# A change to a kernel

A Trainium2 kernel in raw Bass. Each change is traced through the code before it is run; then its result is given, and at the end why.

## The inputs

From the reference program:

~~~python
D_MODEL = 1024
BATCH = 1
SEQ = 512
DEPTH = 1
GRID_W = 64
CTX_LEN = 256
EPS = 1e-6
MLA_HEADS = 8
MLA_NOPE = 64
MLA_ROPE = 32
MLA_V_HEAD = 64
MLA_Q_LORA = 384
MLA_KV_LORA = 256
MLA_WIDTH = MLA_HEADS * MLA_V_HEAD
MLA_SCALE = (MLA_NOPE + MLA_ROPE) ** -0.5
ROPE_AXIS_DIM = MLA_ROPE // 2
ROPE_THETA = 10000.0
Q_BLOCK = 128
GLA_HEADS = 4
GLA_HEAD_K = 128
GLA_HEAD_V = 128
GLA_KEY = GLA_HEADS * GLA_HEAD_K
GLA_VALUE = GLA_HEADS * GLA_HEAD_V
GLA_QSCALE = GLA_HEAD_K ** -0.5
GATE_RANK = 16
GATE_NORM = 16.0
GLA_CHUNK = 64
D_FF = 2816
CONV_W = 3
IN_SPLITS = (MLA_Q_LORA, MLA_KV_LORA, MLA_ROPE, GLA_KEY, GLA_KEY, GLA_VALUE, GLA_VALUE, 2 * GATE_RANK, 2 * D_MODEL)
IN_COLS = sum(IN_SPLITS)
DEPTH_2 = 4
N_MIXERS = 3
N_A = (DEPTH_2 + 2) // 3
N_B = (DEPTH_2 + 1) // 3
N_C = DEPTH_2 // 3
D_RNN = 1280
A_HEADS = 16
A_HEAD_DIM = D_RNN // A_HEADS
A_CONV = 4
LRU_C = 8.0
D_SGU = D_MODEL
SGU_CHUNK = 128
SGU_GROUPS = 8
SGU_GROUP_DIM = D_SGU // SGU_GROUPS
C_CONV = 3
def setup_inputs(seed=0):
    out = dict(first_inputs(seed))
    for name, value in second_inputs(seed + 1).items():
        if name != "x":
            out[name + "_2"] = value
    return out
def setup_inputs(seed=0):
    import zlib
    import numpy as np
    out = dict(_drawn_inputs(seed))
    spreads = {}
    factors = {'b_ada': 2.752,
     'norm1_g': 3.047,
     'q_norm_g': 8.0,
     'kv_norm_g': 7.597,
     'gla_b_decay': 6.361,
     'gla_norm_g': 6.332,
     'conv_b': 39.556,
     'a_gate_a_b_2': 3.757,
     'norm2_g': 7.045}
    for name, (base, spread) in spreads.items():
        noise = np.random.default_rng([zlib.crc32(name.encode()), seed]).standard_normal(out[name].shape)
        drawn = base * np.exp(spread * noise) if base else spread * noise
        out[name] = jnp.asarray(drawn.astype(out[name].dtype))
    for name, factor in factors.items():
        out[name] = (out[name] * factor).astype(out[name].dtype)
    return out
~~~

## The kernel

This version passes the check below. Parts that the changes do not touch are left out, as marked.

~~~python
from contextlib import ExitStack
import numpy as np
import concourse.bass as bass
from concourse import mybir
F32 = mybir.dt.float32
F32R = mybir.dt.float32r
ALU = mybir.AluOpType
ACT = mybir.ActivationFunctionType
AX = mybir.AxisListType
P = 128
D = 1024
KT = D // P
# ... lines 13 to 18 left out
SLOTS = 4
BANKS = 4
TP = 8
LAYERS = 4
RT = 1280 // P
# ... lines 24 to 68 left out
    at, n = {part: OUT_AHEAD + i for i, part in enumerate(AHEAD)}, OUT_KVNORM + 2
    for name, i, count in gla_order():
        at[name, i] = n
# ... lines 72 to 99 left out
GROUP = 4
def unit_of(u):
    group, head, part = u // GROUP, u // 2 % 2, u % 2
# ... lines 103 to 105 left out
OUT_MERGE = OUT_ATT + 2 * UNITS
OUT_MIX = OUT_MERGE + 4 * KT
# ... lines 108 to 123 left out
def build(nc, io, names, upto=None, start_x=False):
    n_panels = io["weights"].shape[0]
    with ExitStack() as whole:
        def sem(name):
            return whole.enter_context(nc.semaphore(name))
        def sb(name, shape, dt=F32):
            return whole.enter_context(nc.sbuf_tensor(name, shape, dt))
        x = sb("x", [P, KT, T])
        h_hi = sb("h_hi", [P, KT, T], F32R)
        h_lo = sb("h_lo", [P, KT, T], F32R)
        w_raw = sb("w_raw", [P, SLOTS, TP * P])
        w_hi = sb("w_hi", [P, SLOTS, TP * P], F32R)
        w_lo = sb("w_lo", [P, SLOTS, TP * P], F32R)
        table = sb("table", [P, names["width"]])
        ones = sb("ones", [P, P])
# ... lines 139 to 141 left out
        square_sum, root, rstd = (norms[:, 2 + i, :] for i in range(3))
# ... lines 143 to 145 left out
        def col(name, i=0):
            return table[:, names[name] + i:names[name] + i + 1]
# ... lines 148 to 162 left out
        M = memory
        acc = whole.enter_context(nc.psum_tensor("acc", [P, BANKS, T], F32))
        stat = whole.enter_context(nc.psum_tensor("stat", [P, T], F32))
        side = whole.enter_context(nc.psum_tensor("side", [P, 3, T], F32))
        raw_in = [sem(f"raw_in{s}") for s in range(SLOTS)]
        hi_made = sem("hi_made")
        panel_made = sem("panel_made")
        panel_used = sem("panel_used")
        out_made = sem("out_made")
        out_taken = [sem(f"out_taken{b}") for b in range(BANKS)]
        const_in = sem("const_in")
        x_in = sem("x_in")
        squared = sem("squared")
        h_hi_made = sem("h_hi_made")
        summed = sem("summed")
# ... lines 178 to 183 stand in the diff
        rec_cl_exp = sem("rec_cl_exp")
        rec_cl_ln = sem("rec_cl_ln")
        rec_cl_made = sem("rec_cl_made")
        rec_tap = sem("rec_tap")
        rec_conv = sem("rec_conv")
        rec_hi_made = sem("rec_hi_made")
# ... lines 190 to 235 left out
        PE_NORMS = 0 if start_x else 2
# ... lines 237 to 243 left out
        def wait_made(eng, o, turn=None):
            eng.wait_ge(out_made, turn.value(o + 1) if turn else o + 1)
        def wait_taken(eng, o, turn=None):
# ... lines 247 to 256 left out
        with ExitStack() as first:
            def fb(name, shape, dt=F32):
                return first.enter_context(nc.sbuf_tensor(name, shape, dt))
# ... lines 260 to 271 left out
            with nc.sbuf_tensor("ada", [P, ADA_SLOTS, D], F32) as ada:
# ... lines 273 to 275 left out
            with ExitStack() as part:
                def fa(name, shape, dt=F32):
                    return part.enter_context(nc.sbuf_tensor(name, shape, dt))
                with ExitStack() as norm_part:
                    xc = norm_part.enter_context(nc.sbuf_tensor("xc", [P, KT, C], F32))
                    with nc.sbuf_tensor("ada_n", [P, 2, D], F32) as ada_n:
                        pass
                    norm_part.enter_context(nc.sbuf_tensor("ada_n_room", [P, 2, D], F32))
                    cvec = norm_part.enter_context(nc.sbuf_tensor("cvec", [P, D], F32))
                    norm_part.enter_context(nc.sbuf_tensor("mod_room", [P, D], F32))
                    mod_rows = norm_part.enter_context(nc.sbuf_tensor("mod_rows", [P, D], F32))
                    ada_more = norm_part.enter_context(nc.sbuf_tensor("ada_more", [P, ADA_FIRST - 2 - ADA_SLOTS, D], F32))
                with nc.sbuf_tensor("low_square", [P, QL * T + KVL * TC], F32) as low_square:
# ... lines 289 to 303 left out
                with nc.sbuf_tensor("zq_tail", [P, T], F32R) as zq_tail:
                    pass
                decay_w = fa("decay_w", [P, GH * P])
                with nc.sbuf_tensor("rope_q", [P, 2, T], F32) as rope_q:
# ... lines 308 to 313 left out
            with ExitStack() as part:
                om_hi = fa("om_hi", [P, 4, T], F32R)
                om_lo = fa("om_lo", [P, 4, T], F32R)
                with ExitStack() as att:
                    def ft(name, shape, dt=F32):
                        return att.enter_context(nc.sbuf_tensor(name, shape, dt))
# ... lines 320 to 322 left out
                    with nc.sbuf_tensor("kv_hi", [P, KVL, TC], F32R) as kv_hi:
# ... lines 324 to 434 left out
        def first_block_sp(sp, load_panel):
# ... lines 436 to 453 left out
            for n in range(SLOTS, 2 * SLOTS):
                sp.wait_ge(panel_made, n - SLOTS + 1)
                load_panel(sp, n % SLOTS, n)
            for i, m in enumerate(range(ADA_FIRST, 6 * KT)):
                load_ada(m)
                if i % 4 == 3:
# ... lines 460 to 466 stand in the diff
                for k in range(n):
                    slot, cols = next_tile()
                    if ready:
                        ready(k)
                    (ah, al), (bh, bl) = parts_a[k], parts_b[k]
                    mm(a[:, 0:wa], w_hi[:, slot, cols], ah, k == 0, False)
                    mm(a[:, 0:wa], w_hi[:, slot, cols], al, False, False)
                    mm(b[:, 0:wb], w_hi[:, slot, cols], bh, k == 0, False)
                    mm(b[:, 0:wb], w_hi[:, slot, cols], bl, False, False)
                    ia = mm(a[:, 0:wa], w_lo[:, slot, cols], ah, False, k == n - 1)
                    if k == n - 1:
                        ia.then_inc(out_made, 1)
                    ib = mm(b[:, 0:wb], w_lo[:, slot, cols], bh, False, k == n - 1)
                ib.then_inc(out_made, 1)
            h_parts = [(h_hi[:, k, :], h_lo[:, k, :]) for k in range(KT)]
# ... lines 482 to 490 left out
            def first_two():
                a, b = begin_out(), begin_out()
                pe.wait_ge(panel_made, 1)
                for k in range(KT + SECOND_LAG):
                    if k < KT:
                        cols = slice(P * k, P * k + P)
                        pe.wait_ge(h_lo_made, k + 1)
# ... lines 498 to 500 left out
                        if k == KT - 1:
                            ins.then_inc(out_made, 1)
                    j = k - SECOND_LAG
                    if j == 0:
                        pe.wait_ge(panel_made, 2)
                    if j >= 0:
                        cols = slice(P * j, P * j + P)
                        ins = mm(b, w_hi[:, 1, cols], h_hi[:, j, :], j == 0, False)
                        if j == KT - 1:
                            ins.then_inc(panel_used, 1)
                        mm(b, w_hi[:, 1, cols], h_lo[:, j, :], False, False)
                        ins = mm(b, w_lo[:, 1, cols], h_hi[:, j, :], False, j == KT - 1)
                ins.then_inc(out_made, 1)
                tile[0] += 2 * TP
            pe.wait_ge(silu_made, 1)
            for j in range(KT):
                ada_block(j)
                if j == 1:
                    pe.wait_ge(summed, KT)
                    pe.matmul(stat[:, :], ones[:, :], square_sum[:, :], start=True, stop=True).then_inc(first_stat, 1)
# ... lines 521 to 526 left out
            pe.wait_ge(root_made, 1)
            for k in range(KT):
                pe.wait_ge(squared, KT + k + 1)
                pe.matmul(stat[:, 0:C], ones[:, :], ctx_squares[:, k, :], start=(k == 0), stop=(k == KT - 1)).then_inc(summed, 1)
            for _ in range(QL - 2 + len(AHEAD)):
                project(h_parts)
            pe.wait_ge(h_lo_made, 2 * KT)
# ... lines 534 to 537 left out
            for k in range(KT):
# ... lines 539 to 542 left out
                for tb in range(KB):
# ... lines 544 to 548 left out
                    if k == KT - 1 and tb < 4:
                        ins.then_inc(out_made, 1)
# ... lines 551 to 553 left out
            def token_sums(tiles, n, at):
# ... lines 555 to 559 left out
                ins.then_inc(out_made, 1)
# ... lines 561 to 563 left out
            def gla_part(name, i):
# ... lines 565 to 569 left out
                if name == "gate":
# ... lines 571 to 575 left out
                    for c0, c1 in ((0, T), (T, TC)):
                        out = begin_out()
                        pe.matmul(out[:, 0:c1 - c0], decay_w[rows, P * h:P * h + P], glow[rows, c0:c1], start=True,
                                  stop=True).then_inc(out_made, 1)
                if name == "turned":
# ... lines 581 to 583 left out
                    for b0, b1 in ((0, 4), (4, KB)):
# ... lines 585 to 587 left out
                        ins.then_inc(out_made, 1)
# ... lines 589 to 612 left out
                if name == "sum":
# ... lines 614 to 617 left out
                    ins.then_inc(out_made, 1)
                if name == "spread":
                    pe.wait_ge(head_diag, i + 1)
                    out = begin_out()
                    pe.matmul(out[:, :], ones[:, :], square[:, i % 2, :], start=True, stop=True).then_inc(out_made, 1)
                if name == "keys":
                    pe.wait_ge(key_diag, 1)
                    for c0, c1 in ((0, T), (T, TC)):
                        out = begin_out()
                        pe.matmul(out[:, 0:c1 - c0], ones[:, :], key_spread[:, c0:c1], start=True, stop=True)\
                          .then_inc(out_made, 1)
# ... lines 629 to 664 left out
            for tb in range(KB):
# ... lines 666 to 672 left out
                ins.then_inc(out_made, 1)
            def scores(u):
                assert turn.out == out_scores(u)
                h, qb = unit_of(u)
                for c0, c1 in ((0, T), (T, TC)):
                    out = begin_out()
                    pe.matmul(out[:, 0:c1 - c0], q_t[0:QK, h, P * qb:P * qb + P], k_t[0:QK, h, c0:c1],
                              start=True, stop=True).then_inc(out_made, 1)
# ... lines 681 to 711 left out
            for u in range(UNITS):
# ... lines 713 to 716 left out
                if u == UNITS - 1:
                    project(h_parts)
                turn_probs(u)
            project(h_parts)
            values(UNITS // GROUP - 1, range(KB))
            assert turn.out == OUT_MERGE + 2
            for m in range(KT):
                if m:
                    project(h_parts)
                    project(h_parts)
                project([(om_hi[:, k, :], om_lo[:, k, :]) for k in range(4)],
                        (lambda k: pe.wait_ge(om_lo_made, k + 1)) if m == 0 else None)
                project([(og_hi[:, k, :], og_lo[:, k, :]) for k in range(4)],
                        (lambda k: pe.wait_ge(og_lo_made, k + 1)) if m == 0 else None)
# ... lines 731 to 741 stand in the diff
                    project([(ff_hi[:, group % 2, k, :], ff_lo[:, group % 2, k, :]) for k in range(n)],
                            (lambda k: pe.wait_ge(ff_lo_made, FF1_GROUPS[group][k] + 1)) if m == 0 else None)
            up(0)
            up(1)
            down(0)
            up(2)
            down(1)
            down(2)
            assert turn.out == FIRST_OUTS and tile[0] % TP == 0
        def first_block_act(act, feed):
# ... lines 752 to 767 left out
            def sq(k, norm, src):
                if norm != 1 and KT * norm + k >= 2:
                    act.wait_ge(summed, KT * norm + k - 1)
                w = sums(norm)
                act.activation(squares(norm, k), src[:, k, 0:w], ACT.Square).then_inc(squared, 1)
            def root_of(norm):
                if norm == 0:
                    act.wait_ge(first_stat, 1)
                elif norm == 1:
                    act.wait_ge(summed, 2 * KT)
                else:
                    act.wait_ge(stat_made, norm + 1 - PE_NORMS)
                if norm:
                    act.wait_ge(rstd_made, norm)
                w = sums(norm)
                act.activation(root[:, 0:w], stat[:, 0:w], ACT.Sqrt, bias=col("eps"), scale=1.0 / D).then_inc(root_made, 1)
# ... lines 784 to 792 left out
            act.wait_ge(rstd_made, 1)
            for k in range(KT):
                act.wait_ge(n_scaled_made, k + 1)
                act.activation(h_hi[:, k, :], x[:, k, :], ACT.Copy).then_inc(h_hi_made, 1)
# ... lines 797 to 802 left out
            def take_root(o, out, n, count):
                wait_made(act, o)
                act.activation(out, bank(o)[:, 0:P * n:P], ACT.Sqrt, bias=col("eps"), scale=1.0 / count).then_inc(out_taken[o % BANKS], 1)
# ... lines 806 to 833 left out
            act.wait_ge(h_lo_made, 2 * KT)
# ... lines 835 to 851 left out
            def gate_logs(u):
# ... lines 853 to 861 left out
                act.activation(ln[:, :], ln[:, :], ACT.Ln, bias=col("one")).then_inc(gla_ln, 1)
# ... lines 863 to 865 left out
            def sum_decays(u):
# ... lines 867 to 875 left out
                act.activation(ke[:, :], b_cum[:, 0:T], ACT.Exp, scale=-1.0 / GATE_NORM).then_inc(gla_e, 1)
            def head_square(h):
# ... lines 878 to 880 left out
                act.activation(square[:, h % 2, :], side[:, h % 2, :], ACT.Square).then_inc(gla_sq, 1)
# ... lines 882 to 903 left out
            for u in range(GLA_STEPS):
# ... lines 905 to 923 left out
                if u == GLA_STEPS - 3:
                    for k in range(QL):
                        act.activation(zq_hi[k], z_q[:, k, :], ACT.Copy, scale=col("q_norm", k)).then_inc(lr_hi, 1)
# ... lines 927 to 956 left out
            def exps(u):
# ... lines 958 to 961 left out
                for i, (c0, c1) in enumerate(((0, T), (T, TC))):
                    act.activation(prob[:, u % 2, c0:c1], bank(o + i)[:, 0:c1 - c0], ACT.Exp, scale=score_scale[:, 0, qb:qb + 1],
                                   bias=att_stat[:, u % 2, 1:2], accum_out=att_stat[:, u % 2, 2 + i:3 + i])\
                       .then_inc(out_taken[(o + i) % BANKS], 1)
            def pair_high(pair):
                act.wait_ge(att_o, pair + 1)
                act.activation(om_hi[:, pair, :], side[:, pair % 2, :], ACT.Copy).then_inc(om_hi_made, 1)
            exps(0)
            for u in range(UNITS):
# ... lines 971 to 977 left out
                act.activation(low_blocks[:, :, cols], side[:, 2, :].rearrange("p (b q) -> p b q", b=4), ACT.Copy)
                act.activation(high_blocks[:, :, cols], stat[:, 0:2 * P].rearrange("p (b q) -> p b q", b=2),
# ... lines 980 to 983 left out
            act.activation(rec_cl[:, 0, :], table[:, names["a_lambda"]:names["a_lambda"] + 2 * RT],
                           ACT.Exp, scale=-1.0).then_inc(rec_cl_exp, 1)
            act.wait_ge(rec_cl_exp, 1)
            act.activation(rec_cl[:, 1, :], rec_cl[:, 0, :], ACT.Ln, bias=col("one")).then_inc(rec_cl_ln, 1)
# ... lines 988 to 990 left out
                    act.wait_ge(mg_lo_made, m - 1)
                take(o, gate_m[:, m % 2, :], func=ACT.Sigmoid)
                take(o + 1, gate_g[:, m % 2, :], func=ACT.Sigmoid)
                act.wait_ge(mg_made, m + 1)
                act.activation(mg_hi[:, m, :], gate_m[:, m % 2, :], ACT.Copy).then_inc(mg_hi_made, 1)
# ... lines 996 to 1002 stand in the diff
            def high(group, i):
                j = FF1_GROUPS[group][i]
                wait_taken(act, out_ff_up(group) + 2 * i + 1)
                act.activation(ff_hi[:, group % 2, i, :], spare_bank[j % 2], ACT.Copy).then_inc(ff_hi_made, 1)
            def up(group):
# ... lines 1008 to 1016 left out
            for k in range(KT):
                wait_taken(act, o + k)
                act.wait_ge(summed, KT * NORM0 + k - 1)
                act.activation(spare_bank[k % 2], x[:, k, :], ACT.Square, scale=col("final1", k)).then_inc(squared, 1)
                if k:
                    act.wait_ge(own_summed, k)
                act.activation(side[:, 0, :], x[:, k, :], ACT.Square).then_inc(own_squared, 1)
# ... lines 1024 to 1026 left out
                act.activation(h_hi[:, k, :], x[:, k, :], ACT.Copy, scale=gain2[:, KT + k:KT + k + 1]).then_inc(h_hi_made, 1)
        last_of = [slice(CHUNK - 1, CHUNK), slice(0, 1)]
        def first_block_dve(dve, feed, feed_low):
# ... lines 1030 to 1037 left out
            def own(ins, s, count):
                ins.then_inc(s, 1)
                dve.wait_ge(s, count)
            def add_up(k, norm):
                w = sums(norm)
                dve.wait_ge(squared, KT * norm + k + 1)
                if k == 0:
                    if norm > PE_NORMS:
                        dve.wait_ge(stat_made, norm - PE_NORMS)
                    dve.tensor_copy(square_sum[:, 0:w], squares(norm, k)).then_inc(summed, 1)
                else:
                    dve.wait_ge(summed, KT * norm + k)
                    dve.tensor_tensor(square_sum[:, 0:w], squares(norm, k), square_sum[:, 0:w], ALU.add)\
                       .then_inc(summed, 1)
            def rstd_of(norm):
                w = sums(norm)
                dve.wait_ge(root_made, norm + 1)
                own(dve.reciprocal(rstd[:, 0:w] if norm < PE_NORMS else side[:, 0, :], root[:, 0:w]), rstd_made, norm + 1)
            def normed(norm, src, k):
                own(dve.tensor_tensor(src[:, k, :], src[:, k, :], rstd[:, 0:sums(norm)], ALU.mult), normed_made, KT * norm + k + 1)
            def modulated(n0, src, hi, lo, s):
                for k in range(KT + 1):
# ... lines 1060 to 1062 left out
                    if k:
                        dve.wait_ge(h_hi_made, n0 + k)
                        dve.tensor_tensor(lo[:, k - 1, :], src[:, k - 1, :], hi[:, k - 1, :].bitcast(F32),
                                          ALU.subtract).then_inc(h_lo_made, 1)
# ... lines 1067 to 1094 left out
            dve.wait_ge(h_lo_made, 2 * KT)
# ... lines 1096 to 1119 left out
            dve.tensor_copy(v_tok[:, 4, :], side[:, 1, :]).then_inc(side_taken, 1)
            dve.tensor_copy(v_tok[:, 5, :], side[:, 2, :]).then_inc(side_taken, 1)
# ... lines 1122 to 1290 left out
            for m in range(KT):
# ... lines 1292 to 1298 left out
                own(dve.tensor_tensor(gm, gm, gg, ALU.add), mg_made, m + 1)
                dve.wait_ge(mg_hi_made, m + 1)
                own(dve.tensor_tensor(mg_lo[:, m, :], gm, mg_hi[:, m, :].bitcast(F32), ALU.subtract), mg_lo_made, m + 1)
            dve.wait_ge(rec_cl_ln, 1)
            for i, scale in ((0, -16.0), (2, 8.0), (3, -8.0)):
                dve.tensor_scalar(rec_cl[:, i, :], rec_cl[:, 1, :], scale, None, ALU.mult).then_inc(rec_cl_made, 1)
            dve.wait_ge(x_in, 32 + 16 * KT)
            def gated_add(o, k, gate):
# ... lines 1307 to 1318 stand in the diff
                        dve.wait_ge(h_lo_made, 2 * KT + k - 1)
                    dve.scalar_tensor_tensor(out=spare_bank[k % 2], in0=x[:, k, :], scalar=gain2[:, k:k + 1], in1=side[:, 0, :],
                                             op0=ALU.mult, op1=ALU.mult).then_inc(n_scaled_made, 1)
                if k:
                    dve.wait_ge(h_hi_made, 2 * KT + k)
                    dve.scalar_tensor_tensor(out=h_lo[:, k - 1, :], in0=spare_bank[(k - 1) % 2], scalar=mod[:, 3 * KT + k - 1, 0:1],
                                             in1=h_hi[:, k - 1, :].bitcast(F32), op0=ALU.add, op1=ALU.subtract).then_inc(h_lo_made, 1)
            def grid(ap):
                return ap.rearrange("p (r c) -> p r c", r=GRID_H)
            def convolved(o, j):
                src, conv = grid(bank(o)), grid(ff_conv[:, j % 2, :])
                wait_made(dve, o)
                link(dve.tensor_scalar(conv, src, col("conv_w", FF1 * 4 + j), col("conv_b", j), ALU.mult, ALU.add))
# ... lines 1332 to 1361 left out
            def both_sums(k):
                scaled_sum, own_sum, own_square = square_sum[:, :], square[:, 0, :], side[:, 0, :]
                dve.wait_ge(squared, KT * NORM0 + k + 1)
                if k == 0:
                    dve.wait_ge(stat_made, NORM0 - PE_NORMS)
# ... lines 1367 to 1377 left out
                dve.scalar_tensor_tensor(out=h_lo[:, k, :], in0=x[:, k, :], scalar=gain2[:, KT + k:KT + k + 1],
                                         in1=h_hi[:, k, :].bitcast(F32), op0=ALU.mult, op1=ALU.subtract).then_inc(h_lo_made, 1)
# ... lines 1380 to 1395 left out
        def _(sp):
            sp.dma_start(table[:, :], io["table"]).then_inc(const_in, 16)
            sp.dma_start(ones[:, :], io["ones"]).then_inc(const_in, 16)
# ... lines 1399 to 1409 left out
            with sp.Fori(0, turns) as it:
                for slot in range(SLOTS):
                    sp.wait_ge(panel_made, it * SLOTS + (lead - SLOTS + slot + 1))
                    load_panel(sp, slot, it * SLOTS + (lead + slot))
            for n in range(lead + SLOTS * turns, n_panels):
                sp.wait_ge(panel_made, n - SLOTS + 1)
# ... lines 1416 to 1421 left out
        def _(pool):
            half = TP * P // 2
            def high(slot):
                pool.tensor_scalar(w_hi[:, slot, 0:half], w_raw[:, slot, 0:half], 1.0, 1.0, ALU.mult, ALU.mult)
                pool.tensor_scalar(w_hi[:, slot, half:], w_raw[:, slot, half:], 1.0, 1.0, ALU.mult, ALU.mult).then_inc(hi_made, 1)
            def low_then_high(slot, made, landed, used):
# ... lines 1428 to 1430 left out
                if used is not None:
                    pool.wait_ge(panel_used, used)
                pool.wait_ge(hi_made, made)
                pool.tensor_tensor(w_lo[:, slot, 0:half], w_raw[:, slot, 0:half], w_hi[:, slot, 0:half].bitcast(F32), ALU.subtract)
                pool.tensor_tensor(w_lo[:, slot, half:], w_raw[:, slot, half:], w_hi[:, slot, half:].bitcast(F32),
                                   ALU.subtract).then_inc(panel_made, 1)
# ... lines 1437 to 1451 left out
        def _(pe):
# ... lines 1453 to 1456 left out
            def next_tile():
                t = tile[0]
                tile[0] += 1
                slot = t // TP % SLOTS
                if t % TP == 0:
                    pe.wait_ge(panel_made, turn.value(t // TP + 1))
                    pending[0] = t >= TP
                return slot, slice(P * (t % TP), P * (t % TP) + P)
            def mm(out, lhs, rhs, start, stop, group=False):
                ins = pe.matmul(out, lhs, rhs, start=start, stop=stop, skip_group_check=group)
                if pending[0]:
                    ins.then_inc(panel_used, 1)
                    pending[0] = False
                return ins
            def skip_to_panel():
                while tile[0] % TP:
                    tile[0] += 1
            def begin_out():
                o = turn.out
                turn.out += 1
                if o >= BANKS:
                    v = o // BANKS
                    pe.wait_ge(out_taken[o % BANKS], turn.value(v, turn.rate // BANKS))
                return bank(o)
            def project(parts, ready=None):
                out = begin_out()
                for k, (hi, lo) in enumerate(parts):
                    slot, cols = next_tile()
                    if ready:
                        ready(k)
                    last = k == len(parts) - 1
                    mm(out, w_hi[:, slot, cols], hi, k == 0, False)
                    mm(out, w_hi[:, slot, cols], lo, False, False)
                    ins = mm(out, w_lo[:, slot, cols], hi, False, last)
                ins.then_inc(out_made, 1)
            h_parts = [(h_hi[:, k, :], h_lo[:, k, :]) for k in range(KT)]
            def down_in_two(parts, ready):
                outs = []
                for ks in (range(0, HALF), range(HALF, len(parts))):
                    for i in range(BANKS):
                        if ks[0] == 0:
                            outs.append(begin_out())
                        out = outs[i]
                        for k in ks:
                            slot, cols = next_tile()
# ... lines 1502 to 1505 left out
                            mm(out, w_hi[:, slot, cols], hi, k == 0, False)
                            mm(out, w_hi[:, slot, cols], lo, False, False)
                            ins = mm(out, w_lo[:, slot, cols], hi, False, last)
                        if last:
                            ins.then_inc(out_made, 1)
                for _ in range(BANKS, KT):
                    project(parts)
            def norm_sum(norm):
                pe.wait_ge(summed, KT * (norm + 1))
# ... lines 1515 to 1520 stand in the diff
                for half in range(2):
                    for m in range(HALF):
                        project(h_parts, ready_h(norm) if half == 0 and m == 0 else None)
                        if half == 0 and m == 0:
                            norm_sum(norm)
                            if inst == 0:
                                pe.wait_ge(own_summed, KT)
                                pe.matmul(side[:, 0, :], ones[:, :], square[:, 0, :], start=True, stop=True).then_inc(own_stat, 1)
                    for m in range(HALF * half, HALF * half + HALF):
                        for gate in range(2):
                            project([(M["rec_hi"][:, k, :], M["rec_lo"][:, k, :]) for k in BD[m]],
                                    lambda i, m=m: wait_taken(pe, rec_x_out(inst, BD[m][i])))
                    skip_to_panel()
                for m in range(RT):
                    project(h_parts)
                down_in_two([(M["rec_hi"][:, k, :], M["rec_lo"][:, k, :]) for k in range(RT)],
                            lambda k: wait_taken(pe, rec_y_out(inst, k)))
            def spatial(norm):
                for half in range(2):
                    outs = [begin_out() for _ in range(4)]
                    for k in range(KT):
# ... lines 1542 to 1544 left out
                        if half == 0:
                            pe.wait_ge(h_lo_made, KT * norm + k + 1 - H_SKIP)
# ... lines 1547 to 1549 left out
                        for tb in range(4):
# ... lines 1551 to 1554 left out
                            if k == KT - 1:
                                ins.then_inc(out_made, 1)
                    if half == 0:
                        pe.wait_ge(rstd_made, norm + 1)
# ... lines 1559 to 1563 left out
                for kind, g in SPATIAL_ORDER:
# ... lines 1565 to 1573 left out
                    ins.then_inc(out_made, 1)
# ... lines 1575 to 1585 left out
            def looped(parts):
                assert tile[0] % TP == 0
                with pe.Fori(0, 2) as it:
                    turn.it, turn.rate = it, SLOTS
                    for _ in range(SLOTS):
                        project(parts)
                turn.it = None
                turn.out += SLOTS
                tile[0] += SLOTS * TP
            def mlp(layer, norm):
                for j in range(8):
                    project(h_parts, ready_h(norm) if j == 0 else None)
                    if j == 0:
                        norm_sum(norm)
                for group in range(1, UG + 1):
                    if group < UG:
                        looped(h_parts)
                    pe.wait_ge(hid_lo_made, FF2 * layer + 8 * group)
                    half = (group - 1) % 2
# ... lines 1605 to 1611 stand in the diff
                (lambda n: recurrent(layer // 3, n), spatial, short_conv)[layer % 3](norm)
# ... lines 1613 to 1619 stand in the diff
                x_ready(k)
                if KT * norm + k >= 2:
                    act.wait_ge(summed, KT * norm + k - 1)
                act.activation(squares(norm, k), x[:, k, :], ACT.Square).then_inc(squared, 1)
                if gain is not None:
                    if k == 0 and h_free:
                        wait_made(act, h_free - 1)
                    act.activation(h_hi[:, k, :], x[:, k, :], ACT.Copy, scale=col(*gain_at(gain, k))).then_inc(h_hi_made, 1)
            def norm_root(norm):
                act.wait_ge(stat_made, norm + 1 - PE_NORMS)
                if norm:
                    act.wait_ge(rstd_made, norm)
                act.activation(root[:, :], stat[:, :], ACT.Sqrt, bias=col("eps_eps" if norm == NORM0 else "eps"), scale=1.0 / D)\
                   .then_inc(root_made, 1)
            def recurrent(inst, layer, norm):
# ... lines 1635 to 1641 left out
                def gates(o, m):
                    wait_made(act, o)
                    act.activation(M["rec_a"][:, m, :], bank(o), ACT.Sigmoid,
                                   bias=col("a_gate_a_b", RT * inst + m)).then_inc(out_taken[o % BANKS], 1)
                    wait_made(act, o + 1)
                    act.activation(bank(o + 1), bank(o + 1), ACT.Sigmoid,
                                   bias=col("a_gate_x_b", RT * inst + m)).then_inc(rec_ig, 1)
                def decays(done, gate_o):
                    for i in range(HALF + 1):
                        if i < HALF:
# ... lines 1652 to 1656 left out
                            act.activation(M["rec_u"][:, i, :], a, ACT.Tanh, scale=rec_cl[:, 2, m:m + 1]).then_inc(rec_tanh, 1)
                            act.activation(decay_square()[i], a, ACT.Exp, scale=rec_cl[:, 0, m:m + 1]).then_inc(rec_tanh, 1)
                        if i:
# ... lines 1660 to 1662 left out
                            act.activation(a, a, ACT.Exp, scale=rec_cl[:, 3, m:m + 1]).then_inc(rec_decay, 1)
                def roots(done, part):
                    for i in part:
                        act.wait_ge(rec_ratio, done + i + 1)
                        act.activation(s_at[i], M["rec_u"][:, i, :], ACT.Sqrt).then_inc(rec_sqrt, 1)
# ... lines 1668 to 1674 left out
                if inst == 0:
                    act.wait_ge(own_stat, 1)
                    act.activation(square[:, 1, :], side[:, 0, :], ACT.Sqrt, bias=col("eps"), scale=1.0 / D).then_inc(own_root, 1)
# ... lines 1678 to 1708 left out
            def spatial(layer, norm):
# ... lines 1710 to 1714 left out
                for half in range(2):
                    for tb in range(4):
                        wait_made(act, o)
                        act.activation(M["sgu_v"][:, tb, 512 * half:512 * half + 512], bank(o), ACT.Gelu_apprx_tanh,
                                       scale=M["sgu_stat"][:, 0, tb:tb + 1]).then_inc(out_taken[o % BANKS], 1)
# ... lines 1720 to 1727 left out
                act.activation(M["sgu_stat"][:, 2, :], M["sgu_stat"][:, 1, :], ACT.Sqrt, bias=col("eps"),
                               scale=1.0 / D).then_inc(sgu_root, 1)
# ... lines 1730 to 1762 left out
            def gain_at(gain, k):
                name, layer = gain
                return name, KT * layer + k
            if start_x:
                act.wait_ge(const_in, CONSTS)
                for k in range(KT):
                    feed(k, NORM0, ("norm_mix", 0), lambda k: act.wait_ge(x_in, 16 * KT), None)
            else:
                first_block_act(act, feed)
            norm = NORM0
            for layer in range(LAYERS)[:upto]:
                (lambda l, n: recurrent(l // 3, l, n), spatial, short_conv)[layer % 3](layer, norm)
                o = mix_down(layer)
                for k in range(KT):
                    feed(k, norm + 1, ("norm_mlp", layer), lambda k: wait_taken(act, o + k), o)
                mlp(layer, norm + 1)
                norm += 2
                o = mlp_down(layer)
# ... lines 1781 to 1787 stand in the diff
                dve.wait_ge(squared, KT * norm + k + 1)
                if k == 0:
                    if norm > PE_NORMS:
                        dve.wait_ge(stat_made, norm - PE_NORMS)
                    dve.tensor_copy(square_sum[:, :], squares(norm, k)).then_inc(summed, 1)
                else:
                    dve.wait_ge(summed, KT * norm + k)
                    dve.tensor_tensor(square_sum[:, :], squares(norm, k), square_sum[:, :], ALU.add).then_inc(summed, 1)
                return h
            def feed_low(k, norm, gain):
                name, layer = gain
                dve.wait_ge(h_hi_made, KT * norm + k + 1 - H_SKIP)
                dve.scalar_tensor_tensor(out=h_lo[:, k, :], in0=x[:, k, :], scalar=col(name, KT * layer + k),
                                         in1=h_hi[:, k, :].bitcast(F32), op0=ALU.mult, op1=ALU.subtract).then_inc(h_lo_made, 1)
            def norm_rstd(norm):
                dve.wait_ge(root_made, norm + 1)
                dve.reciprocal(rstd[:, :], root[:, :]).then_inc(rstd_made, 1)
                dve.wait_ge(rstd_made, norm + 1)
            def add_to_x(o, k, turn=None):
                wait_made(dve, o, turn)
                tile = x[:, k, :] if turn is None else x[:, bass.ds(turn.it * SLOTS + k, 1), :].rearrange("p a t -> p (a t)")
                dve.tensor_tensor(tile, bank(o), tile, ALU.add).then_inc(out_taken[o % BANKS], 1)
# ... lines 1810 to 1813 left out
            def recurrent(inst, layer, norm):
# ... lines 1815 to 1818 left out
                def scaled_bank(o, made_sem):
                    wait_made(dve, o)
                    dve.tensor_tensor(bank(o), bank(o), rstd[:, :], ALU.mult).then_inc(made_sem, 1)
                def convolved(o, m):
# ... lines 1823 to 1826 left out
                    for back in range(A_TAPS):
                        tap = w[A_TAPS - 1 - back]
                        dve.wait_ge(rec_tap, n0 + back + 1)
                        if back == 0:
                            dve.tensor_scalar(acc_, xr, tap, col("a_conv_b", first + m), ALU.mult, ALU.add).then_inc(rec_tap, 1)
# ... lines 1832 to 1862 left out
                def first_norm(i):
                    if i == 0:
                        dve.wait_ge(own_root, 1)
                        dve.reciprocal(square[:, 1, :], square[:, 1, :]).then_inc(own_rstd, 1)
# ... lines 1867 to 1934 left out
            def spatial(layer, norm):
# ... lines 1936 to 1942 left out
                dve.tensor_copy(M["sgu_stat"][:, 0, :], side[:, 0, 0:4]).then_inc(sgu_col_taken, 1)
                o += 8
                dve.wait_ge(sgu_root, 1)
                dve.reciprocal(M["sgu_stat"][:, 3, :], M["sgu_stat"][:, 2, :]).then_inc(sgu_norm, 1)
# ... lines 1947 to 1950 left out
                for kind, g in SPATIAL_ORDER:
                    if kind == "u":
                        wait_made(dve, o)
                        dve.tensor_tensor(M["sgu_u"][:, g, :], bank(o), rstd[:, :], ALU.mult).then_inc(out_taken[o % BANKS], 1)
# ... lines 1955 to 1973 left out
            def short_conv(layer, norm):
# ... lines 1975 to 1978 left out
                for m in range(KT):
# ... lines 1980 to 1984 left out
                    dve.tensor_tensor(g, bank(o), rstd[:, :], ALU.mult).then_inc(out_taken[o % BANKS], 1)
                    taken(o)
                    wait_made(dve, o + 1)
                    dve.tensor_tensor(xv, bank(o + 1), rstd[:, :], ALU.mult).then_inc(out_taken[(o + 1) % BANKS], 1)
# ... lines 1989 to 1999 left out
                    dve.tensor_tensor(b, bank(o + 2), rstd[:, :], ALU.mult).then_inc(out_taken[(o + 2) % BANKS], 1)
# ... lines 2001 to 2021 left out
            def mlp(layer, norm):
# ... lines 2023 to 2028 left out
                for group in range(1, UG + 1):
                    if group < UG:
# ... lines 2031 to 2035 left out
                        dve.wait_ge(hid_lo_made, FF2 * layer + 8 * (group + 1))
                        with dve.Fori(0, 2) as it:
                            turn.it = it
                            for k in range(SLOTS):
                                add_to_x(o + k, k, turn)
                        o += 8
# ... lines 2042 to 2054 stand in the diff
                for k in range(KT):
                    feed(k, NORM0)
                    feed_low(k, NORM0, ("norm_mix", 0))
            else:
                first_block_dve(dve, feed, feed_low)
            norm = NORM0
            for layer in range(LAYERS)[:upto]:
                o = (lambda l, n: recurrent(l // 3, l, n), spatial, short_conv)[layer % 3](layer, norm)
                assert o == mix_down(layer)
                add_and_feed(o, norm + 1, ("norm_mlp", layer))
                o = mlp(layer, norm + 1)
                assert o == mlp_down(layer)
# ... lines 2067 to 2075 stand in the diff
def packed(tiles):
    n = len(tiles)
    pad = -n % TP
    if pad:
        tiles = np.concatenate([tiles, np.zeros((pad, P, P), tiles.dtype)])
    return tiles.reshape(-1, TP, P, P).transpose(0, 2, 1, 3)
def moving(w, k0, kt, c0, cols):
    part = w[P * k0:P * (k0 + kt), c0:c0 + cols]
    return part.reshape(kt, P, cols // P, P).transpose(0, 2, 1, 3).reshape(-1, P, P)
def block_diagonal(gate_w, m, k):
    tile = np.zeros((P, P), gate_w.dtype)
# ... lines 2087 to 2135 left out
    return np.asarray(a).reshape(-1, P).T
def second_table(g):
    return {
        "norm_mix": features(g["norm_mix_g_2"]), "norm_mlp": features(g["norm_mlp_g_2"]),
        "last_g": features(g["final_norm_g_2"]), "a_conv_w": features(g["a_conv_w_2"]),
        "a_conv_b": features(g["a_conv_b_2"]), "a_gate_a_b": features(g["a_gate_a_b_2"]),
        "a_gate_x_b": features(g["a_gate_x_b_2"]), "a_lambda": features(g["a_lambda_2"]),
        "b_norm_g": features(g["b_norm_g_2"]), "c_conv_w": features(g["c_conv_w_2"]),
        "eps": np.full((P, 1), EPS, np.float32), "eps_eps": np.full((P, 1), EPS * EPS, np.float32), "one": np.ones((P, 1), np.float32),
    }
def second_constants(g):
    w_s, bias = g["b_w_s_2"][0], g["b_s_bias_2"][0]
    s = np.arange(P)
    return {
        "ones": np.ones((P, P), np.float32),
        "sgu_mask": (s[:, None] <= s[None, :]).astype(np.float32),
        "sgu_w": w_s.transpose(2, 0, 1), "sgu_bias": np.broadcast_to(bias[None], (P, SG, P)),
    }
def input_columns(w_in):
    sizes = {"q": 384, "kv": 256, "rope": ROPE, "gq": 512, "gk": 512, "gv": 512, "gr": 512, "glow": 32, "gates": 2 * D}
    out, at = {}, 0
# ... lines 2157 to 2161 left out
def first_block_panels(g):
    w = input_columns(g["w_in"][0])
    zero = np.zeros((D, 16), w["q"].dtype)
# ... lines 2165 to 2174 left out
    out.append(packed(np.concatenate([panels_by_column(uq, 0, QL, m) for m in range(HEADS)])))
    ukv = g["w_ukv"][0].reshape(KVL * P, HEADS, 2, 64)
    uk, uv = (ukv[:, :, i].reshape(KVL * P, HEADS * 64) for i in range(2))
    out.append(packed(np.concatenate([panels_by_column(uk, 0, KVL, m) for m in range(HEADS // 2)])))
# ... lines 2179 to 2181 left out
        out.append(packed(np.concatenate([panels_by_column(g[n][0], 0, 4, m) for n in ("w_br_mla", "w_br_gla")])))
# ... lines 2183 to 2196 left out
def ada_tile(w, m):
    if m < ADA_FIRST:
        pair, group = m // ADA_GROUPS, m % ADA_GROUPS
        part = w[2 * P * pair:2 * P * (pair + 1), T * group:T * (group + 1)]
# ... lines 2201 to 2212 left out
    same = s // CHUNK == c // CHUNK
# ... lines 2214 to 2217 left out
    tiles = lambda a: np.asarray(a).T.reshape(KT, P, -1).transpose(1, 0, 2)
# ... lines 2219 to 2232 left out
    columns = first_table(g) | second_table(g)
    names, width = {}, 0
    for name, part in columns.items():
# ... lines 2236 to 2249 left out
~~~

## The check

Each version is built for the chip and then run in the instruction-level simulator with its race detector on. The run must end, and the outputs must be finite and agree with the reference within bounds. A version can fail by a data race, a semaphore race, a deadlock, NaN or inf, wrong values, a read of memory that it has not written, or a refusal by the build. The simulator fills memory that was never written with NaN and refuses most reads of bytes that still belong to an earlier tile.

## Change 1, to the kernel above

~~~diff
--- before.py
+++ after.py
@@ -178,6 +178,7 @@
         h_lo_made = sem("h_lo_made")
         stat_made = sem("stat_made")
         root_made = sem("root_made")
+        quarter_rstd = sem("quarter_rstd")
         rstd_made = sem("rstd_made")
         hid_hi_made = sem("hid_hi_made")
         hid_lo_made = sem("hid_lo_made")
@@ -460,7 +461,7 @@
                     n = 2 * SLOTS + i // 4
                     sp.wait_ge(panel_made, n - SLOTS + 1)
                     load_panel(sp, n % SLOTS, n)
-        def first_block_pe(pe, turn, next_tile, mm, begin_out, project, tile, norm_sum, skip_to_panel):
+        def first_block_pe(pe, turn, next_tile, mm, begin_out, project, tile, norm_sum, skip_to_panel, quarter_norm):
             def both(parts_a, parts_b, wa, wb, ready=None):
                 a, b = begin_out(), begin_out()
                 n = len(parts_a)
@@ -731,11 +732,34 @@
             for m in range(KT):
                 project([(mg_hi[:, k, :], mg_lo[:, k, :]) for k in range(KT)],
                         (lambda k: pe.wait_ge(mg_lo_made, k + 1)) if m == 0 else None)
-            norm_sum(2)
+            quarter_norm(2, 0)
+            def first_up():
+                a, b = begin_out(), begin_out()
+                for k in range(KT):
+                    pe.wait_ge(h_lo_made, 2 * KT + k + 1)
+                    slot, cols = next_tile()
+                    mm(a, w_hi[:, slot, cols], h_hi[:, k, :], k == 0, False)
+                    mm(a, w_hi[:, slot, cols], h_lo[:, k, :], False, False)
+                    ins = mm(a, w_lo[:, slot, cols], h_hi[:, k, :], False, k == KT - 1)
+                    if k == 0:
+                        pe.wait_ge(panel_made, tile[0] // TP + 2)
+                    if k == KT - 1:
+                        ins.then_inc(out_made, 1)
+                    slot = (slot + 1) % SLOTS
+                    ins = mm(b, w_hi[:, slot, cols], h_hi[:, k, :], k == 0, False)
+                    if k == KT - 1:
+                        ins.then_inc(panel_used, 1)
+                    mm(b, w_hi[:, slot, cols], h_lo[:, k, :], False, False)
+                    ins = mm(b, w_lo[:, slot, cols], h_hi[:, k, :], False, k == KT - 1)
+                ins.then_inc(out_made, 1)
+                tile[0] += TP
             def up(group):
                 for j in FF1_GROUPS[group]:
+                    if j == 0:
+                        first_up()
+                        continue
                     for part in range(2):
-                        project(h_parts, (lambda k: pe.wait_ge(h_lo_made, 2 * KT + k + 1)) if j == 0 and part == 0 else None)
+                        project(h_parts)
             def down(group):
                 n = len(FF1_GROUPS[group])
                 for m in range(KT):
@@ -996,7 +1020,9 @@
             for k in range(KT):
                 wait_taken(act, OUT_MIX + k)
                 sq(k, 2, x)
-            root_of(2)
+            act.wait_ge(stat_made, 3 - PE_NORMS)
+            act.wait_ge(rstd_made, 2)
+            act.activation(root[:, 0:P], stat[:, 0:P], ACT.Sqrt, bias=col("eps"), scale=1.0 / D).then_inc(root_made, 1)
             for k in range(KT):
                 act.wait_ge(n_scaled_made, 2 * KT + k + 1)
                 act.activation(h_hi[:, k, :], spare_bank[k % 2], ACT.Identity, bias=mod[:, 3 * KT + k, 0:1]).then_inc(h_hi_made, 1)
@@ -1307,12 +1333,12 @@
                 wait_made(dve, o)
                 take(dve.scalar_tensor_tensor(out=x[:, k, :], in0=bank(o), scalar=mod[:, gate * KT + k, 0:1], in1=x[:, k, :],
                                               op0=ALU.mult, op1=ALU.add), o)
-            for k in range(KT + 1):
-                if k < KT:
-                    gated_add(OUT_MIX + k, k, 2)
-                if k:
-                    add_up(k - 1, 2)
-            rstd_of(2)
+            for k in range(KT):
+                gated_add(OUT_MIX + k, k, 2)
+                add_up(k, 2)
+            dve.wait_ge(root_made, 3)
+            own(dve.reciprocal(root[:, 0:P], root[:, 0:P]), quarter_rstd, 1)
+            dve.wait_ge(rstd_made, 3)
             for k in range(KT + 1):
                 if k < KT:
                     if k >= 2:
@@ -1515,6 +1541,18 @@
                 if norm:
                     pe.wait_ge(root_made, norm)
                 pe.matmul(stat[:, :], ones[:, :], square_sum[:, :], start=True, stop=True).then_inc(stat_made, 1)
+            def quarter_norm(norm, nth):
+                pe.wait_ge(summed, KT * (norm + 1))
+                pe.wait_ge(root_made, norm)
+                for g in range(4):
+                    ins = pe.matmul(stat[32 * g:32 * g + 32, 0:P], ones[:, 0:32], square_sum[:, P * g:P * g + P], start=True, stop=True,
+                                    tile_position=(0, 32 * g))
+                ins.then_inc(stat_made, 1)
+                pe.wait_ge(quarter_rstd, nth + 1)
+                for g in range(4):
+                    ins = pe.matmul(side[:, 0, P * g:P * g + P], ones[32 * g:32 * g + 1, :], root[32 * g:32 * g + 1, 0:P],
+                                    start=True, stop=True, tile_position=(32 * g, 0))
+                ins.then_inc(rstd_made, 1)
             def ready_h(norm):
                 return lambda k: pe.wait_ge(h_lo_made, KT * norm + k + 1 - H_SKIP)
             def recurrent(inst, norm):
@@ -1605,7 +1643,7 @@
                     looped([(M["hid_hi"][:, half, k, :], M["hid_lo"][:, half, k, :]) for k in range(8)])
             pe.wait_ge(const_in, CONSTS)
             if not start_x:
-                first_block_pe(pe, turn, next_tile, mm, begin_out, project, tile, norm_sum, skip_to_panel)
+                first_block_pe(pe, turn, next_tile, mm, begin_out, project, tile, norm_sum, skip_to_panel, quarter_norm)
             norm = NORM0
             for layer in range(LAYERS)[:upto]:
                 assert turn.out == first_out["mix", layer]
@@ -1613,7 +1651,7 @@
                 assert turn.out == first_out["mlp", layer]
                 mlp(layer, norm + 1)
                 norm += 2
-            norm_sum(norm)
+            quarter_norm(norm, 1)
         @block.scalar
         def _(act):
             def feed(k, norm, gain, x_ready, h_free):
@@ -1781,7 +1819,9 @@
                 last = layer == len(range(LAYERS)[:upto]) - 1
                 for k in range(KT):
                     feed(k, norm, None if last else ("norm_mix", layer + 1), lambda k: wait_taken(act, o + k), o)
-            norm_root(norm)
+            act.wait_ge(stat_made, norm + 1 - PE_NORMS)
+            act.wait_ge(rstd_made, norm)
+            act.activation(root[:, 0:P], stat[:, 0:P], ACT.Sqrt, bias=col("eps"), scale=1.0 / D).then_inc(root_made, 1)
         @block.vector
         def _(dve):
             def feed(k, norm, h=True):
@@ -2042,13 +2082,17 @@
                 taken(o - 1)
                 return o
             def add_and_feed(o, norm, gain):
+                if gain is None:
+                    for k in range(KT):
+                        add_to_x(o + k, k)
+                        feed(k, norm)
+                    return
                 for k in range(KT + 1):
                     if k < KT:
                         add_to_x(o + k, k)
                     if k:
                         feed(k - 1, norm)
-                        if gain is not None:
-                            feed_low(k - 1, norm, gain)
+                        feed_low(k - 1, norm, gain)
             dve.wait_ge(const_in, CONSTS)
             if start_x:
                 dve.wait_ge(x_in, 16 * KT)
@@ -2067,9 +2111,11 @@
                 norm += 2
                 last = layer == len(range(LAYERS)[:upto]) - 1
                 add_and_feed(o, norm, None if last else ("norm_mix", layer + 1))
-            norm_rstd(norm)
+            dve.wait_ge(root_made, norm + 1)
+            dve.reciprocal(root[:, 0:P], root[:, 0:P]).then_inc(quarter_rstd, 1)
+            dve.wait_ge(rstd_made, norm + 1)
             for k in range(KT):
-                dve.scalar_tensor_tensor(out=x[:, k, :], in0=x[:, k, :], scalar=col("last_g", k), in1=rstd[:, :],
+                dve.scalar_tensor_tensor(out=x[:, k, :], in0=x[:, k, :], scalar=col("last_g", k), in1=side[:, 0, :],
                                          op0=ALU.mult, op1=ALU.mult).then_inc(scaled, 1)
 def panels_by_column(w, k0, kt, m):
     return w[P * k0:P * (k0 + kt), P * m:P * (m + 1)].reshape(kt, P, P)
~~~

### Trace

1. The hunks, in order.
- New semaphore `quarter_rstd`; `first_block_pe` takes `quarter_norm`.
- PE: `norm_sum(2)` becomes `quarter_norm(2, 0)`; `first_up` interleaves the first two up projections (two `acc` banks, two weight slots, `panel_made`, `panel_used`, `out_made`, `h_lo_made`).
- ACT: `root_of(2)` becomes a Sqrt of `stat[:, 0:P]` into `root[:, 0:P]`.
- DVE: `gated_add` and `add_up` lose their lag; `rstd_of(2)` becomes an in-place reciprocal on `root[:, 0:P]`, then a wait on `rstd_made` 3.
- `quarter_norm`: four column-tiled matmuls into `stat[32g:32g+32, 0:P]`, four row-tiled matmuls into `side[:, 0, P*g:P*g+P]`; it increments `stat_made` and `rstd_made`.
- PE end: `quarter_norm(norm, 1)`. ACT end: the same narrow Sqrt.
- `add_and_feed` without lag when `gain is None`.
- DVE end: reciprocal on `root`, final scaling reads `side[:, 0, :]`.

2. Arithmetic of `quarter_norm`. T is 512 (SEQ, and four groups of P). First matmul g: lhsT `ones[:, 0:32]` (K=128, M=32), rhs `square_sum[:, 128g:128g+128]`; partition 32g+i, column c gets the sum for token 128g+c. Four g cover all 128 partitions of `stat[:, 0:P]`, so the Sqrt reads nothing unwritten. Output partitions 0, 32, 64, 96 match `tile_position=(0, 32 * g)`. The second set has K=1 on partition 32g: `ones[32g:32g+1, :]` times `root[32g:32g+1, 0:P]` spreads rstd of tokens 128g..128g+127 over all partitions, columns 128g onward. Row position 32g matches the operands' start. `side[:, 0, :]` ends as the same rstd that `rstd_of(2)` wrote there (`norm < PE_NORMS` is false for 2). The values are right if the writes land cleanly.

3. Semaphore counts at norm 2, with PE_NORMS = 2. PE increments `stat_made` to 1; ACT waits `3 - PE_NORMS` = 1. `root_made` goes 2 to 3; DVE waits 3. DVE increments `quarter_rstd` to 1; PE waits `nth + 1` = 1. PE increments `rstd_made` 2 to 3; DVE waits 3. Can the move of the increment from DVE to PE be confused with another? The first two come from `rstd_of(0)` and `rstd_of(1)`, with `own` waiting on each, and they precede the `quarter_rstd` increment on DVE, which PE waits for. The fourth comes from DVE after its wait on 3. One increment per norm is kept. At the end `quarter_rstd` reaches 2 against the wait 2. The chain summed, stat, root, quarter, rstd has no cycle.

4. `root` reuse. The reciprocal now writes `root[:, 0:P]` and PE reads it. The next Sqrt, `norm_root(3)`, waits `act.wait_ge(rstd_made, norm)` = 3, raised by the last spreading matmul. The Trainium skill, TensorE: Matmul & The Clock Gate, states that matmuls start and end in program order, so one increment on the last tile covers the four. That closes the overwrite. `stat` is next written by `norm_sum(3)` after `pe.wait_ge(root_made, 3)`.

5. Unlagged DVE loops. Trip k=0: `gated_add` takes bank OUT_MIX, ACT passes `wait_taken(act, OUT_MIX)`, squares (waiting `summed >= 15`, long met), DVE waits `squared >= 17`. Trip k=3: ACT waits `summed >= 18`, raised by `add_up(1)`. Trip k=7: `summed >= 22` from `add_up(5)`, result 24 = `KT * (norm + 1)`. ACT waits only on earlier DVE work, so there is no deadlock. `add_and_feed` with `gain is None` has the same form with `add_to_x` and `feed`; `feed_low` was skipped there already.

6. `first_up` tile counts. The eight KT-tile projections before it each use one panel; let p be the first panel, `tile[0]` = 8p, assuming alignment, which the lag into `slot + 1` needs and which `assert ... tile[0] % TP == 0` checks only at the end. k=0: `next_tile` waits `panel_made >= p+1`, sets pending, and the first `mm(a...)` increments `panel_used`. `tile[0]` is 8p+1, so the wait is `p + 2`: panel p+1 is made. k=7: the first `mm(b...)` increments `panel_used`, after the last read of panel p by `a`; `pending` is false, so no double increment. `tile[0]` goes 8p+8 to 8p+16. Total: two increments, as before. Can panel p+1 be made before panel p is released? Its slot last held panel p-3, released long before. `first_two` has the same shape with slots 0 and 1; Pool's exact `used` value is in left-out lines 1437 to 1451. `out_made` rises for `a` then `b`, in order, on different banks. No finding.

7. Earlier users of `side[:, 0, :]` against the new PE write. At norm 2 its last printed reader is `pair_high` on ACT (`side[:, pair % 2, :]`), which raises `om_hi_made`; the projections waiting `om_lo_made` lie earlier on PE, with DVE's low parts in left-out lines. After the write, DVE reads it behind `rstd_made` 3. ACT later writes it (`own_squared`) after `wait_taken(act, o + k)` of the down outputs, which DVE takes after those reads. At the end the spatial layer's read `side[:, 0, 0:4]` precedes the DVE reciprocal that PE waits on. These orders hold.

8. The four column-tiled writes into `stat`. One bank, four different quadrants, each with `start=True`. The Trainium skill, PSUM — Partial Sum Buffer, says column tiles may write disjoint partitions of one bank at once and that the zero region is bank by quadrant. No group clears another's bits.

9. The four row-tiled writes into `side[:, 0, ...]`. `side` is `[P, 3, T]` fp32, so `side[:, 0, :]` is 512 × 4 = 2048 bytes, one bank. g=0 writes bytes 0..511 from row tile 0, g=1 bytes 512..1023 from row tile 32, g=3 bytes 1536..2047 from row tile 96, each over all 128 partitions, hence all four quadrants. Repeated `start=True` does no harm to data, since nothing accumulates. Is anything placed between the writes? The loop is `for g in range(4): ins = pe.matmul(side[:, 0, P * g:P * g + P], ..., tile_position=(32 * g, 0))` with the only `then_inc` after the loop and no `wait_ge` inside. Matmuls in distinct row groups run concurrently, a few ns apart. The Trainium skill, PSUM — Partial Sum Buffer, states that different row tiles cannot access one bank at the same time, that software must synchronise them, and that two such writes into one bank and quadrant raise the collision error at four or more fp32 columns; disjoint columns do not help. Here each has 128 columns. Program order of start and end does not prevent overlap. This is an unsynchronised bank conflict, in raw Bass with no tracker to add a wait.

10. Build and space. No new SBUF or PSUM tensor, one more semaphore. The final `scalar_tensor_tensor` has one PSUM tensor input, which is legal. Tile positions match start partitions at 0, 32, 64, 96.

11. Weighing. Counts, coverage and values close in steps 2 to 8. The one open fault is step 9: the g=0 and g=1 spreading matmuls of `quarter_norm(2, 0)` write the same bank of `side` from different row tiles with no wait, on every schedule, and again at the final norm. The forecast is failure as a PSUM bank conflict, met at the first `quarter_norm`; a refusal at build time for the same pair is the lesser alternative.

Verdict before the run: it fails with a data race (chance of passing: 17 in 100).

### Result

The version failed with a data race.

~~~text
PsumBankConflict: PSUM bank conflict (core 0): PE WRITE(side) and the earlier PE WRITE(side) both use PSUM bank 5, partitions 0-31, and nothing orders them: the earlier instruction is PE instruction #2380 and engine PE is only synchronized with PE instructions through #2379. PSUM collision: two Tensor Engine matmuls from different row tiles (stationary operands at SBUF partitions 0 and 32, tiling mode 32x128) write the same PSUM bank quadrant (partitions 0-127 and 0-127) without ordering. The PE array runs different row tiles of one tiling mode concurrently; on trn2 this is NRT error 1004 (PSUM_COLLISION) at 4 or more fp32 columns per matmul and silently wrong sums at 1-2 columns.
Prior Instruction I-3202 :  PE Matmult wait:S[quarter_rstd]>=1 out=[dt.float32@side_set:[[1536, 128], [1, 128]]] in=[dt.float32@norms_set+1536:[[2560, 1], [1, 128]], dt.float32@ones_set:[[128, 1], [1, 128]]] start_tensor_calc=True stop_tensor_calc=True tile_size=(32, 128) tile_position=(0, 0) 
Current Instruction I-3203 :  PE Matmult out=[dt.float32@side_set+128:[[1536, 128], [1, 128]]] in=[dt.float32@norms_set+83456:[[2560, 1], [1, 128]], dt.float32@ones_set+4096:[[128, 1], [1, 128]]] start_tensor_calc=True stop_tensor_calc=True tile_size=(32, 128) tile_position=(32, 0) 
~~~

## Trying a fix

Step 9 found it: instructions I-3202 and I-3203, stationary at SBUF partitions 0 and 32, are its g=0 and g=1 spreads into `side`, bank 5. Each spread needs a completion wait on its predecessor; a shared loop cures both `quarter_norm` calls. The column-tiled loop has one row tile.

~~~diff
--- before.py
+++ after.py
@@ -180,4 +180,5 @@
         root_made = sem("root_made")
         quarter_rstd = sem("quarter_rstd")
+        quarter_spread = sem("quarter_spread")
         rstd_made = sem("rstd_made")
         hid_hi_made = sem("hid_hi_made")
@@ -1551,6 +1552,10 @@
                 pe.wait_ge(quarter_rstd, nth + 1)
                 for g in range(4):
+                    if g:
+                        pe.wait_ge(quarter_spread, 3 * nth + g)
                     ins = pe.matmul(side[:, 0, P * g:P * g + P], ones[32 * g:32 * g + 1, :], root[32 * g:32 * g + 1, 0:P],
                                     start=True, stop=True, tile_position=(32 * g, 0))
+                    if g < 3:
+                        ins.then_inc(quarter_spread, 1)
                 ins.then_inc(rstd_made, 1)
             def ready_h(norm):
~~~

Each of the first three spreads raises `quarter_spread` on completion and the next waits for it, at 1, 2, 3 in the first call and 4, 5, 6 in the second. The fourth alone raises `rstd_made`, so its count stands. No increment can precede the wait that should not count it. One more semaphore is used. The main risk is a second fault so far hidden, in `first_up` or in left-out users of `side`; the steps checked weigh towards a pass. Chance of passing: 86 in 100.

The patched version passed the check.

The patched version passed in the simulator; it was not run on a chip. The run confirms that completion waits on `quarter_spread` remove the conflict, and both calls of `quarter_norm` share them. The patch cures the fault. It gives up the overlap of the four spreads and takes one more semaphore; the rest of the change stays. No printed line shows another place to mend.

## Why change 1 failed

The rule that decides the case is the one cited in step 9, and the message agrees: different row tiles of one tiling mode may not write one bank and quadrant together, and software must order them. Disjoint columns do not help. Before the change DVE's `reciprocal` wrote `side[:, 0, :]` at norm 2, and `norm_sum` issued one full-array matmul, so no row tiles met. A chip would be harmed: at 128 columns, both sources give error 1004 (not run on a chip).

The trace in hindsight. Step 9 decided it, naming the pair and rule that the message reports.

The result settles step 11's alternative: the build accepted the pair. The pitch 1536 of `side` confirms T = 512, inferred in step 2. The patched version keeps `first_up`, the unlagged loops and the column-tiled `stat` writes, so the simulator accepted what steps 3 to 8 closed.

Resting on left-out lines: step 3 (the calls `rstd_of(0)`, `rstd_of(1)`), step 4 (`NORM0` taken as 3), step 6 (panel alignment, Pool's `used`), step 7 (DVE's `om_lo` parts). The collision at the final norm was not reported by a run of its own: the failing run stopped at the first call, and in the patched version both calls carry the waits.

To carry over. When a change adds matmuls whose `tile_position` row differs, work out the PSUM bank and quadrants each one writes: within one tiling mode, a shared bank and quadrant needs a wait or an explicit drain between them, separate banks or quadrants, or one row tile for them all. Column tiles on different quadrants of one bank need none of these.
